# A change to a kernel

A Trainium2 kernel in raw Bass for eight cores. Each change is traced through the code before it is run; then its result is given, and at the end why.

## The inputs

From the reference program:

~~~python
D_MODEL = 1024
BATCH = 8
SEQ = 2048
DEPTH = 1
DEC_BATCH = 128
DEC_SEQ = 4
HG_HEADS = 4
HG_DK = 128
HG_DV = 128
HG_WIDTH = HG_HEADS * HG_DK
GDN_HEADS = 4
GDN_DK = 128
GDN_DV = 128
GDN_QK = GDN_HEADS * GDN_DK
GDN_V = GDN_HEADS * GDN_DV
CONV_W = 4
CONV_CH = 2 * GDN_QK + GDN_V
MEM_LEN = 256
MEM_HEADS = 4
MEM_HD = 128
MEM_WIDTH = MEM_HEADS * MEM_HD
N_BRANCH = 3
FF_RAW = -(-8 * D_MODEL // 3)
FFN_HIDDEN = -(-FF_RAW // 256) * 256
IN_WIDTH = 4 * HG_WIDTH + CONV_CH + GDN_V + 2 * GDN_HEADS + MEM_WIDTH + N_BRANCH * D_MODEL
CHUNK = 64
EPS = 1e-6
F32 = jnp.float32
def setup_inputs(seed: int = 0) -> dict:
    key = jax.random.key(seed)
    ks = iter(jax.random.split(key, 32))
    def nrm(shape, scale):
        return jax.random.normal(next(ks), shape, F32) * scale
    def gain(shape):
        return 1.0 + nrm(shape, 0.05)
    a_log = jnp.log(jax.random.uniform(next(ks), (DEPTH, GDN_HEADS), F32, 1.0, 16.0))
    dtv = jnp.exp(jax.random.uniform(next(ks), (DEPTH, GDN_HEADS), F32,
                                     math.log(1e-3), math.log(1e-1)))
    dt_bias = dtv + jnp.log(-jnp.expm1(-dtv))
    return {
        "x_prompt": nrm((BATCH, SEQ, D_MODEL), 1.0),
        "x_sample": nrm((DEC_BATCH, DEC_SEQ, D_MODEL), 1.0),
        "mem_prompt": nrm((BATCH, MEM_LEN, D_MODEL), 1.0),
        "cache_mem_k": nrm((DEPTH, DEC_BATCH, MEM_LEN, MEM_HEADS, MEM_HD), 1.0),
        "cache_mem_v": nrm((DEPTH, DEC_BATCH, MEM_LEN, MEM_HEADS, MEM_HD), 1.0),
        "state_hgrn": nrm((DEPTH, DEC_BATCH, HG_HEADS, HG_DK, HG_DV), 0.5),
        "state_gdn": nrm((DEPTH, DEC_BATCH, GDN_HEADS, GDN_DK, GDN_DV), 0.1),
        "state_gdn_conv": nrm((DEPTH, DEC_BATCH, CONV_W - 1, CONV_CH), 1.0),
        "hg_lb_logits": nrm((DEPTH + 1, HG_WIDTH), 0.5),
        "g_pre_mix": gain((DEPTH, D_MODEL)),
        "w_in": nrm((DEPTH, D_MODEL, IN_WIDTH), D_MODEL ** -0.5),
        "w_conv": nrm((DEPTH, CONV_W, CONV_CH), 0.5),
        "a_log": a_log,
        "dt_bias": dt_bias,
        "g_hg_out": gain((DEPTH, HG_WIDTH)),
        "g_gdn_out": gain((DEPTH, GDN_DV)),
        "g_mem": gain((DEPTH, D_MODEL)),
        "w_mem_kv": nrm((DEPTH, D_MODEL, 2 * MEM_WIDTH), D_MODEL ** -0.5),
        "w_br_hg": nrm((DEPTH, HG_WIDTH, D_MODEL), HG_WIDTH ** -0.5),
        "w_br_gdn": nrm((DEPTH, GDN_V, D_MODEL), GDN_V ** -0.5),
        "w_br_mem": nrm((DEPTH, MEM_WIDTH, D_MODEL), MEM_WIDTH ** -0.5),
        "w_out": nrm((DEPTH, D_MODEL, D_MODEL), D_MODEL ** -0.5),
        "g_post_mix": gain((DEPTH, D_MODEL)),
        "g_pre_ffn": gain((DEPTH, D_MODEL)),
        "w_ffn_in": nrm((DEPTH, D_MODEL, 2 * FFN_HIDDEN), D_MODEL ** -0.5),
        "w_ffn_out": nrm((DEPTH, FFN_HIDDEN, D_MODEL), FFN_HIDDEN ** -0.5),
        "g_post_ffn": gain((DEPTH, D_MODEL)),
    }
~~~

## The kernel

This version passes the check below. Parts that the changes do not touch are left out, as marked.

~~~python
import numpy as np
import ml_dtypes
import concourse.bass as bass
import concourse.mybir as mybir
from concourse.ap import AP
from concourse.bass_utils import run_bass_kernel_spmd
F32 = mybir.dt.float32
BF16 = mybir.dt.bfloat16
AF = mybir.ActivationFunctionType
ALU = mybir.AluOpType
NCORES = 8
D = 1024
SEQ = 2048
# ... lines 14 to 23 left out
SB_TOP = 229344
# ... lines 25 to 92 left out
class Eng:
# ... lines 94 to 101 left out
    def up(self, signal):
        stage = signal.split("_")[0] + "_" + self.name
        self.total[stage] = self.total.get(stage, 0) + 1
        if self.dry:
            sem, at = self.counts.setdefault(signal, (stage, []))
            assert sem == stage, signal
            at.append(self.total[stage])
        return self.sems[stage]
    def wait_ge(self, signal, val):
        if self.dry or val <= 0:
            return
        sem = signal
        if signal in self.counts:
            sem, at = self.counts[signal]
            val = at[val - 1]
        else:
            assert signal in self.sems or "ld" in signal or "st" in signal, signal
        if val > self.seen.get(sem, 0):
            self.h.wait_ge(self.sems[sem], val)
            self.seen[sem] = val
# ... lines 122 to 129 left out
class Mem:
    def __init__(self, nc, off):
        self.nc = nc
        self.off = off
        self.n = 0
    def __call__(self, name, shape, dtype):
        per = 2 if dtype == BF16 else 4
        for s in shape[1:]:
            per *= s
        off = (self.off + 31) // 32 * 32
        assert off + per <= SB_TOP, "SBUF overflow: %s (%d bytes at %d)" % (name, per, off)
        self.off = off + per
        return self.nc.alloc_sbuf_tensor_at(name, list(shape), dtype, offset=off)
def emit_program(counts, dry):
    nc = bass.Bass("TRN2", target_bir_lowering=False)
    S = Sems(nc)
# ... lines 146 to 163 left out
    w_out = din("w_out", [D, D])
    g_post_mix = din("g_post_mix", [D])
    w_ffn_in = din("w_ffn_in", [22, 128, 8, 2, 128])
# ... lines 167 to 187 left out
    sb = Mem(nc, SB_BASE)
    cst = sb("cst", [128, NCONST], BF16)
    vec = sb("vec", [128, NVEC], F32)
    rows = sb("rows", [128, 16], F32)
    OFF_W = 28000
    assert sb.off <= OFF_W, sb.off
# ... lines 194 to 239 left out
    def norm_sp(e, pre, bufs, tiles):
        for t, (src, rows, _) in enumerate(tiles):
            e.wait_ge(pre + "xs", t - 2)
            e.h.dma_start(out=bufs[0][t % 3][0:rows, :], in_=src).then_inc(S["%sld%d" % (pre, t % 3)], 16)
    def norm_act(e, pre, bufs, tiles):
# ... lines 245 to 247 left out
        for r in range(n + 1):
            if r >= 1:
# ... lines 250 to 259 left out
                e.h.activation(out=xs[t % 3][0:rows, :], in_=xb[t % 3][0:rows, :], func=AF.Copy,
# ... lines 261 to 266 left out
    def norm_pe(e, pre, bufs, tiles):
        e.wait_ge("ld_cst", 16)
        for t, (_, rows, _) in enumerate(tiles):
# ... lines 270 to 276 left out
    def norm_dve(e, pre, bufs, tiles, gname, dst):
        e.h.memset(bufs[3][:, :], 0.0).then_inc(e.up(pre + "st0"), 1)
        for t, (_, rows, tok0) in enumerate(tiles):
# ... lines 280 to 283 left out
    x_tiles = [(x_prompt[128 * t:128 * t + 128, :], 128, 128 * t) for t in range(16)] + [(x_sample[:, :], 64, SEQ)]
    m_tiles = [(mem_prompt[128 * t:128 * t + 128, :], 128, 128 * t) for t in range(2)]
    sb = Mem(nc, OFF_W)
    wgd = sb("wgd", [128, 8, 2056], BF16)
    whg = sb("whg", [128, 8, 2048], BF16)
    off_dead = sb.off
# ... lines 290 to 298 left out
    off_live = sb.off
# ... lines 300 to 353 left out
    ohs_2 = [sb("ohs%d" % i, [128, 512], BF16) for i in two]
    cvo = Mem(nc, off_dead + 48 * 256)("cvo", [64, 1536], F32)
    OFF_SMP = sb.off
# ... lines 357 to 367 left out
    OFF_SMP_END = sb.off
# ... lines 369 to 451 left out
    def loop_setup_pool(e):
        for i, (c0, c1) in enumerate(WG_COLS):
            e.h.dma_start(out=wgd[:, :, c0:c1], in_=w_in_v[:, :, 2048 + c0:2048 + c1]).then_inc(S["ld_wgd%d" % i], 16)
        for i, (c0, c1) in enumerate(WH_COLS):
# ... lines 456 to 561 left out
    def place_act(e, n, g):
# ... lines 563 to 570 left out
        if n == 16:
            h.activation(out=cx[:, 4 * g:4 * g + 4, :, 3:7],
                         in_=h4(b, 64).rearrange("p c (i t) -> p c i t", i=NS), func=AF.Copy).then_inc(e.up("a_cx"), 1)
        else:
            if n == 15:
                h.activation(out=ccv[:, 4 * g:4 * g + 4, :], in_=h4(b, 128)[:, :, 125:128],
                             func=AF.Copy).then_inc(e.up("a_ccv"), 1)
            h.activation(out=cext[:, 4 * g:4 * g + 4, 3:131], in_=h4(b, 128), func=AF.Copy).then_inc(e.up("a_cx"), 1)
# ... lines 579 to 581 left out
        for half in range(2):
# ... lines 583 to 686 left out
    def a_act(e, n):
# ... lines 688 to 694 left out
        if smp:
            for cb in range(3):
                e.wait_ge("a_pcv", cb + 1)
                h.activation(out=cvo[:, cb * 512:(cb + 1) * 512], in_=bank("cv%d" % cb, n)[0:64, :],
                             func=AF.Copy).then_inc(e.up("a_cvo"), 1)
# ... lines 700 to 705 left out
        h.activation(out=gcol[0:W, :], in_=bank("gt", n)[0:W, 0:12], func=AF.Copy).then_inc(e.up("a_gc"), 1)
# ... lines 707 to 932 left out
    def b_act(e, n):
# ... lines 934 to 939 left out
        h.activation(out=NT[0:T, :, 0:T], in_=PSB[3][0:T, 0:512].rearrange("p (h t) -> p h t", h=4)[:, :, 0:T],
                     func=AF.Copy).then_inc(e.up("b_NT"), 1)
        yield
        cur = 0
        for k in range(1, K):
            yield
            nxt = 1 - cur
            if k < K - 1:
                e.wait_ge("b_lt", 5 * n + k)
                h.activation(out=Tn[nxt][0:T, :, 0:T], in_=h4(PS[4 - k % 2], T, T), func=AF.Copy).then_inc(e.up("b_Tc"), 1)
            e.wait_ge("b_lp", 6 * n + k)
            h.activation(out=(PT_s if smp else PTb[nxt])[0:T, :, 0:T], in_=h4(PS[3 + k % 2], T, T), func=AF.Copy).then_inc(e.up("b_Pc"), 1)
# ... lines 952 to 954 left out
        h.activation(out=(nwT_s if smp else nwT)[:, :, 0:T], in_=h4(PS[7], T), func=AF.Copy,
# ... lines 956 to 960 left out
        h.activation(out=vnew[0:T, :, :], in_=h4(PS[7], 128, T), func=AF.Copy).then_inc(e.up("b_vn"), 1)
# ... lines 962 to 965 left out
        h.activation(out=gSbf[:, :, :], in_=gS32[:, :, :], func=AF.Copy).then_inc(e.up("b_Sbf"), 1)
# ... lines 967 to 1053 left out
    def p_act(e, n):
# ... lines 1055 to 1061 left out
        h.activation(out=of(hv_2, n)[0:W, :], in_=bank("hv", n)[0:W, :], func=AF.Copy).then_inc(e.up("p_v"), 1)
# ... lines 1063 to 1163 left out
        for half in range(2):
# ... lines 1165 to 1189 left out
    def k_act(e, n):
# ... lines 1191 to 1197 left out
        h.activation(out=(ktok_s if smp else ktok)[0:T, :, :], in_=PSB[BANK["hk", n]][0:T, 0:512].rearrange("p (h d) -> p h d", h=4),
                     func=AF.Copy).then_inc(e.up("k_ktok"), 1)
# ... lines 1200 to 1203 left out
        for b in range(2):
            e.wait_ge("k_S2", 2 * n + b + 1)
            h.activation(out=hSbf[:, :, :], in_=hS32[:, :, :], func=AF.Copy).then_inc(e.up("k_Sb"), 1)
# ... lines 1207 to 1293 left out
    wbr = Mem(nc, OFF_W)("wbr", [128, 3, 4, D], BF16)
    wq = Mem(nc, OFF_W + 24576)("wmq", [128, 8, 512], BF16)
    wg = [Mem(nc, 60896 + 6144 * fc if fc < 6 else 131552 + 6144 * (fc - 6))("wgate%d" % fc, [128, 8, 3, 128], BF16)
# ... lines 1297 to 1299 left out
    mrgT = Mem(nc, OFF_MRG)("mrgT", [128, 8, NTOK], BF16)
    sb = Mem(nc, OFF_MRG)
    memnT = sb("memnT", [128, 8, MEM], BF16)
    mxs = [sb("mxs%d" % i, [128, D], BF16) for i in range(2)]
    wkv = Mem(nc, 112128)("wkv", [128, 8, 1024], BF16)
    mnst = Mem(nc, 128512)("mnst", [128, 96], F32)
    sb = Mem(nc, 131552)
    m_bufs = ([sb("mxt%d" % i, [128, D], F32) for i in range(2)], mxs, mxs, mnst)
    OFF_STREAM = 143840
    sb = Mem(nc, OFF_STREAM)
# ... lines 1310 to 1314 left out
    OFF_ST = sb.off
    gS0 = sb("gS0", [128, 4, 4, 128], F32)
    hS0 = sb("hS0", [128, 4, 4, 128], F32)
    OFF_SB = sb.off
    S0bf = sb("S0bf", [128, 4, 4, 128], BF16)
    OFF_VM = sb.off
    gvnm = sb("gvnm", [64, 4, 512], BF16)
    hvm = sb("hvm", [64, 4, 512], BF16)
    Vc = Mem(nc, OFF_ST)("mVc", [128, 4, 2, 512], BF16)
    KcT = Mem(nc, OFF_ST + 8192)("mKcT", [128, 4, 4, 256], BF16)
    Kc = Mem(nc, OFF_SB)("mKc", [128, 4, 2, 512], BF16)
    kvo = Mem(nc, OFF_VM)("mkvo", [128, 2, 2, 512], F32)
    Pv = Mem(nc, OFF_VM + 4096)("mPv", [16, 4, 256], BF16)
    qz = Mem(nc, OFF_VM + 6144)("mqz", [128, 4, 16, 16], BF16)
# ... lines 1329 to 1341 left out
    OFF_VN = sb.off
    vnT = sb("vnT", [128, 4, 64], BF16)
    OFF_OS = sb.off
# ... lines 1345 to 1348 left out
    ogS = Mem(nc, OFF_VN)("ogS", [128, 256], BF16)
    ohS = Mem(nc, OFF_OS)("ohS", [128, 256], BF16)
    ETv = sb("mETv", [128, 4, 2, 16], BF16)
    omemS = sb("omemS", [128, 4, 64], BF16)
    assert sb.off <= OFF_SMP, (sb.off, OFF_SMP)
# ... lines 1354 to 1400 left out
    def kv_pool(e):
# ... lines 1402 to 1412 left out
        for b, wsrc in enumerate((w_br_hg, w_br_gdn, w_br_mem)):
# ... lines 1414 to 1437 left out
    def kv_act(e):
# ... lines 1439 to 1444 left out
        for hd in range(4):
            e.wait_ge("m_pk", hd + 1)
            h.activation(out=KT[:, hd, :], in_=PS[hd % 2][:, 0:MEM], func=AF.Copy).then_inc(e.up("m_kt"), 1)
        for mt in range(2):
            for kv in range(2):
                e.wait_ge("m_pkv", 2 * mt + kv + 1)
                h.activation(out=kvo[:, kv, mt, :], in_=PS[2 + kv][:, :], func=AF.Copy).then_inc(e.up("m_kvo"), 1)
# ... lines 1452 to 1546 left out
    def merge_out_act(e, i):
        t0, W = gw(i // 8)
        e.wait_ge("g_ad", 2 * i + 2)
        e.h.activation(out=mrgT[:, i % 8, t0:t0 + W], in_=acc[i % 2][:, 0:W], func=AF.Copy, scale=0.5).then_inc(e.up("g_mo"), 1)
# ... lines 1551 to 1640 left out
    def mem_act(e, g):
        h = e.h
        for heads in mem_steps(g):
            for hd, j, r in heads:
                if r == 0:
                    e.wait_ge("m_q", j + 1)
                    e.wait_ge("m_s", j - 1)
                    h.activation(out=mqT[j % 2][:, :], in_=mb("q", j)[:, 0:256], func=AF.Copy,
# ... lines 1649 to 1657 left out
                if r == 5:
                    e.wait_ge("m_tr", j + 1)
                    e.wait_ge("m_o", j - 1)
                    h.activation(out=ET[j % 2][:, :, :].rearrange("p c t -> p (c t)"), in_=mbb("t", j)[:, 0:512],
                                 func=AF.Copy).then_inc(e.up("m_ET"), 1)
# ... lines 1663 to 1706 left out
    def hst_act(e, u):
        h = e.h
        for r in range(10):
            if r < 2:
                e.wait_ge("ld_hs", 16 * (u + 1))
                e.wait_ge("bs_o", u)
                for ii in (2 * r, 2 * r + 1):
                    h.activation(out=S0bf[:, ii, :, :], in_=hS0[:, ii, :, :], func=AF.Copy).then_inc(e.up("ks_c"), 1)
            elif r < 4:
# ... lines 1716 to 1721 left out
                for ii in (2 * r - 4, 2 * r - 3):
                    i = 4 * u + ii
                    h.activation(out=hvm[0:64, ii, :], in_=hv_2[2][0:64, :], func=AF.Copy,
                                 scale=bmf[0:64, i:i + 1]).then_inc(e.up("ks_vm"), 1)
            elif r == 4:
                e.wait_ge("ks_o", u + 1)
                h.activation(out=oSh[:, :, 16 * u:16 * u + 16], in_=mb("ho", u)[:, 0:64].rearrange("p (h t) -> p h t", h=4),
                             func=AF.Copy).then_inc(e.up("ks_oc"), 1)
# ... lines 1730 to 1792 left out
    def gst_act(e, u):
# ... lines 1794 to 1796 left out
        for r in range(13):
            if r < 2:
                e.wait_ge("ld_gs", 16 * (u + 1))
                e.wait_ge("ks_o", u + 1)
                for ii in (2 * r, 2 * r + 1):
                    h.activation(out=S0bf[:, ii, :, :], in_=gS0[:, ii, :, :], func=AF.Copy).then_inc(e.up("bs_c"), 1)
            elif r == 3:
                e.wait_ge("bs_u", u + 1)
                e.wait_ge("m_z", 3)
                h.activation(out=vnT[:, :, 16 * u:16 * u + 16], in_=mb("gu", u)[:, 0:64].rearrange("p (h t) -> p h t", h=4),
                             func=AF.Copy).then_inc(e.up("bs_vt"), 1)
            elif 5 <= r < 7:
                e.wait_ge("bs_tr", u + 1)
                e.wait_ge("bs_S", 4 * u)
                for ii in (2 * r - 10, 2 * r - 9):
                    i = 4 * u + ii
                    h.activation(out=gvnm[0:64, ii, :], in_=mbb("gt", u)[0:64, 0:512], func=AF.Copy,
                                 scale=bmf[0:64, i:i + 1]).then_inc(e.up("bs_vm"), 1)
            elif r == 8:
                e.wait_ge("bs_o", u + 1)
                h.activation(out=oSg[:, :, 16 * u:16 * u + 16], in_=mb("go", u)[:, 0:64].rearrange("p (h t) -> p h t", h=4),
                             func=AF.Copy).then_inc(e.up("bs_oc"), 1)
# ... lines 1819 to 1835 left out
        for r in range(13):
            if 1 <= r < 5:
                i = 4 * u + r - 1
                e.wait_ge("bs_c", i + 1)
                h.tensor_tensor(out=gS0[:, r - 1, :, :], in0=gS0[:, r - 1, :, :],
                                in1=AP(eGbc_s, 4 * i + 3, [[256, 128], [64, 4], [0, 128]]),
                                op=ALU.mult).then_inc(e.up("bs_m"), 1)
            yield
    def nrm_pe(e):
        h = e.h
        b = muse(e, "qs", 0)
        e.wait_ge("ld_xns", 16)
        for hd in range(4):
            for k in range(8):
                ins = h.matmul(b[:, hd * 64:hd * 64 + 64], lhsT=wq[:, k, hd * 128:(hd + 1) * 128], rhs=xnS[:, k, :],
                               start=(k == 0), stop=(k == 7))
        ins.then_inc(e.up("v_q"), 1)
        yield
        b = muse(e, "gn", 0)
        e.wait_ge("n_sg", 1)
        h.matmul(b[:, 0:256], lhsT=ones, rhs=sqS[:, :], start=True, stop=False)
        h.matmul(b[:, 0:256], lhsT=ones, rhs=sqq_2[2][:, :], start=False, stop=True).then_inc(e.up("n_mg"), 1)
        yield
        b = muse(e, "hn", 0)
        e.wait_ge("n_sh", 1)
        h.matmul(b[:, 0:256], lhsT=ones, rhs=sqS[:, :]).then_inc(e.up("n_mh"), 1)
        yield
    def nrm_act(e):
        h = e.h
        flat = lambda t: t[:, :, :].rearrange("p h t -> p (h t)")
        e.wait_ge("v_q", 1)
        e.wait_ge("v_z", 1)
        for ii in range(4):
            h.activation(out=AP(qz, ii * 20, [[1024, 128], [256, 4], [64, 4], [1, 4]]),
                         in_=mb("qs", 0)[:, 0:256].rearrange("p (h q t) -> p h q t", h=4, q=4)[:, :, :, 4 * ii:4 * ii + 4],
                         func=AF.Copy, scale=-SC).then_inc(e.up("v_qz"), 1)
        e.wait_ge("bs_oc", 4)
        h.activation(out=sqS[:, :], in_=flat(oSg), func=AF.Square, scale=1.0 / OSC).then_inc(e.up("n_sg"), 1)
        yield
        e.wait_ge("n_mg", 1)
        h.activation(out=sqS[:, :], in_=flat(oSh), func=AF.Square).then_inc(e.up("n_sh"), 1)
        h.activation(out=lnvS[:, :], in_=mb("gn", 0)[:, 0:256], func=AF.Ln, scale=OSC * OSC / 128,
                     bias=512.0 * EPS * EPS).then_inc(e.up("n_lg"), 1)
        e.wait_ge("n_lg", 1)
        h.activation(out=lnvS[:, :], in_=lnvS[:, :], func=AF.Exp, scale=-0.5).then_inc(e.up("n_eg"), 1)
        e.wait_ge("n_mh", 1)
        e.wait_ge("n_og", 1)
        h.activation(out=lnvS[:, :], in_=mb("hn", 0)[:, 0:256], func=AF.Ln, scale=1.0 / 128, bias=EPS).then_inc(e.up("n_lh"), 1)
        e.wait_ge("n_lh", 1)
        h.activation(out=lnvS[:, :], in_=lnvS[:, :], func=AF.Exp, scale=-0.5).then_inc(e.up("n_eh"), 1)
        yield
        yield
    def nrm_dve(e):
        h = e.h
        flat = lambda t: t[:, :, :].rearrange("p h t -> p (h t)")
        yield
        e.wait_ge("n_eg", 1)
        h.tensor_tensor(out=lnvS[:, :], in0=flat(oSg), in1=lnvS[:, :], op=ALU.mult).then_inc(e.up("n_g1"), 1)
        e.wait_ge("n_g1", 1)
        h.scalar_tensor_tensor(out=ogS[:, :], in0=lnvS[:, :], scalar=vc("gghalf"), in1=flat(zsg_2[2]),
                               op0=ALU.mult, op1=ALU.mult).then_inc(e.up("n_og"), 1)
        yield
        e.wait_ge("n_eh", 1)
        h.tensor_tensor(out=lnvS[:, :], in0=flat(oSh), in1=lnvS[:, :], op=ALU.mult).then_inc(e.up("n_h1"), 1)
        e.wait_ge("n_h1", 1)
        h.tensor_tensor(out=ohS[:, :], in0=lnvS[:, :], in1=thg_2[2][:, :], op=ALU.mult).then_inc(e.up("n_oh"), 1)
        yield
    def cache_pool(e, u):
        h = e.h
        def load_k(u):
            h.dma_start(out=Kc[:, :, :, :], in_=ck_v[:, 4 * u:4 * u + 4, :, :]).then_inc(S["ld_kc"], 16)
        if u == 0:
            e.wait_ge("ks_u", 16)
            h.memset(qz[:, :, :, :], 0.0).then_inc(e.up("v_z"), 1)
            e.wait_ge("bs_S", 16)
            load_k(0)
            e.wait_ge("st_gs", 64)
        e.wait_ge("v_o", u)
        h.dma_start(out=Vc[:, :, :, :], in_=cv_v[:, 4 * u:4 * u + 4, :, :]).then_inc(S["ld_vc"], 16)
        for s in range(22):
# ... lines 1916 to 1921 stand in the diff
        for s in range(22):
            if 8 <= s < 12:
                i = 4 * u + s - 8
                muse(e, "kt", i)
                e.wait_ge("ld_kc", 16 * (u + 1))
                for hd in range(4):
                    for c in range(2):
                        ins = h.transpose(out=mbb("kt", i)[:, hd * 256 + c * 128:hd * 256 + c * 128 + 128],
                                          in_=Kc[:, s - 8, c, hd * 128:(hd + 1) * 128], identity=ident)
                ins.then_inc(e.up("v_tr"), 1)
            if s == 13:
                e.wait_ge("v_kc", 4 * u + 4)
                e.wait_ge("v_qz", 4)
                for p in range(2):
                    b = muse(e, "sc%d" % p, u)
                    for hl in range(2):
                        hd = 2 * p + hl
                        for ii in range(4):
                            ins = h.matmul(b[0:16, hl * 256:(hl + 1) * 256], lhsT=qz[:, hd, 4 * u + ii, :],
                                           rhs=KcT[:, ii, hd, :], start=(ii == 0), stop=(ii == 3))
                    ins.then_inc(e.up("v_s"), 1)
            if s == 17:
                muse(e, "pt", u)
                e.wait_ge("v_P", u + 1)
                for hd in range(4):
                    for c in range(2):
                        ins = h.transpose(out=mbb("pt", u)[:, hd * 32 + c * 16:hd * 32 + c * 16 + 16],
                                          in_=Pv[0:16, hd, c * 128:(c + 1) * 128], identity=C("ident", 16, 16))
                ins.then_inc(e.up("v_pt"), 1)
            if s == 20:
                b = muse(e, "vo", u)
                e.wait_ge("ld_vc", 16 * (u + 1))
                e.wait_ge("v_ET", u + 1)
                for hd in range(4):
                    for ii in range(4):
                        for c in range(2):
                            ins = h.matmul(b[:, hd * 16 + 4 * ii:hd * 16 + 4 * ii + 4], lhsT=Vc[:, ii, c, hd * 128:(hd + 1) * 128],
                                           rhs=ETv[:, hd, c, 4 * ii:4 * ii + 4], start=(c == 0), stop=(c == 1))
                ins.then_inc(e.up("v_o"), 1)
            yield
    def cache_act(e, u):
        h = e.h
        for s in range(22):
            if 9 <= s < 13:
                i = 4 * u + s - 9
                e.wait_ge("v_tr", i + 1)
                e.wait_ge("v_s", 2 * u)
                if u == 0:
                    e.wait_ge("st_hs", 64)
                h.activation(out=KcT[:, s - 9, :, :].rearrange("p h m -> p (h m)"), in_=mbb("kt", i)[:, 0:1024],
                             func=AF.Copy).then_inc(e.up("v_kc"), 1)
            if s == 15:
                e.wait_ge("v_mn", 2 * u + 2)
                e.wait_ge("v_pt", u)
                e.wait_ge("m_z", 2)
                for hd in range(4):
                    c0 = 4 * u + hd
                    h.activation(out=Pv[0:16, hd, :], in_=mb("sc%d" % (hd // 2), u)[0:16, (hd % 2) * 256:(hd % 2) * 256 + 256],
                                 func=AF.Exp, scale=-1.0, bias=sden[0:16, 16 + c0:17 + c0],
                                 accum_out=sden[0:16, c0:c0 + 1]).then_inc(e.up("v_ex"), 1)
            if s == 18:
                e.wait_ge("v_pt", u + 1)
                e.wait_ge("v_o", u)
                h.activation(out=ETv[:, :, :, :].rearrange("p h c t -> p (h c t)"), in_=mbb("pt", u)[:, 0:128],
                             func=AF.Copy).then_inc(e.up("v_ET"), 1)
            yield
    def cache_dve(e, u):
        h = e.h
        for s in range(22):
            if s == 14:
                for p in range(2):
                    c0 = 16 + 4 * u + 2 * p
                    e.wait_ge("v_s", 2 * u + p + 1)
                    e.wait_ge("m_z", 2)
                    h.tensor_reduce(out=sden[0:16, c0:c0 + 2], in_=mb("sc%d" % p, u)[0:16, :].rearrange("p (c m) -> p c m", c=2),
                                    axis=mybir.AxisListType.X, op=ALU.min).then_inc(e.up("v_mn"), 1)
            if s == 16:
                e.wait_ge("v_ex", 4 * u + 4)
                h.reciprocal(out=sden[0:16, 32 + 4 * u:36 + 4 * u], in_=sden[0:16, 4 * u:4 * u + 4]).then_inc(e.up("v_rc"), 1)
                e.wait_ge("v_rc", u + 1)
                h.tensor_tensor(out=Pv[0:16, :, :], in0=Pv[0:16, :, :], in1=bc_free(sden[0:16, 32 + 4 * u:36 + 4 * u], 256),
                                op=ALU.mult).then_inc(e.up("v_P"), 1)
            if s == 21:
                e.wait_ge("v_o", u + 1)
                h.tensor_copy(out=omemS[:, :, 16 * u:16 * u + 16],
                              in_=mb("vo", u)[:, 0:64].rearrange("p (h t) -> p h t", h=4)).then_inc(e.up("v_om"), 1)
            yield
    def nothing(e, *_):
        return
        yield
    def groups(e, merge, mem, hst, gst, nrm, cache):
        weave(mem(e, 0))
        for g in range(9):
            parts = [merge(e, g)]
            if g < 7:
                parts.append(mem(e, g + 1))
            if g < 4:
                parts.append(hst(e, g))
                parts.append(gst(e, g))
            elif g < 8:
                if g == 4:
                    parts.append(nrm(e))
                parts.append(cache(e, g - 4))
            weave(*parts[1:], parts[0])
    OFF_H = OFF_W
    OFF_H_END = OFF_H + 17 * 4096
    assert OFF_H_END <= OFF_MRG
    OFF_HNT = SB_TOP - 33792
# ... lines 2030 to 2036 stand in the diff
    ojk = sb("ojk", [128, D], BF16)
    ojunk = sb("ojunk", [128, 512], BF16)
    ohs = [sb("ohs%d" % i, [128, D], BF16) for i in range(2)]
    ostat = sb("ostat", [128, 100], F32)
    assert sb.off <= OFF_ST
    def merge_done(e):
        e.wait_ge("g_mo", 72)
# ... lines 2044 to 2060 stand in the diff
        for t, (src, rows, _) in enumerate(x_tiles):
            e.wait_ge("o_h", t - 1)
            e.h.dma_start(out=oxt[t % 2][0:rows, :], in_=src).then_inc(S["ld_ox%d" % (t % 2)], 16)
            if t >= 2:
                e.h.dma_start(out=h_d[128 * t - 256:128 * t - 128, :], in_=hall[:, t - 2, :]).then_inc(S["st_h"], 16)
        e.wait_ge("o_h", 17)
        e.h.dma_start(out=h_d[15 * 128:16 * 128, :], in_=hall[:, 15, :]).then_inc(S["st_h"], 16)
        e.h.dma_start(out=h_d[16 * 128:16 * 128 + 64, :], in_=hall[0:64, 16, :]).then_inc(S["st_h"], 16)
    def out_pe(e):
        h = e.h
        merge_done(e)
        e.wait_ge("ld_wo", 128)
        for r in range(19):
            if r < 17:
                _, rows, tok0 = x_tiles[r]
                for half in range(2):
                    i = 2 * r + half
# ... lines 2078 to 2084 stand in the diff
                rows = x_tiles[t][1]
                e.wait_ge("o_hs", t + 1)
                e.wait_ge("o_hn", t - 1)
                for k in range(8):
                    ins = h.transpose(out=PSB[4 + t % 2][:, k * 128:k * 128 + rows],
                                      in_=ohs[t % 2][0:rows, k * 128:(k + 1) * 128], identity=C("ident", rows, rows))
                ins.then_inc(e.up("o_tr"), 1)
    def out_act(e):
        h = e.h
        merge_done(e)
        e.wait_ge("o_st0", 1)
        for r in range(18):
            if r < 17:
                rows = x_tiles[r][1]
                for half in range(2):
                    i = 2 * r + half
                    e.wait_ge("o_pm", i + 1)
                    e.wait_ge("o_sq", i)
                    h.activation(out=ojunk[0:rows, :], in_=PS[i % 4][0:rows, :], func=AF.Square,
                                 accum_out=ostat[0:rows, i:i + 1]).then_inc(e.up("o_sq"), 1)
                e.wait_ge("o_sum", r + 1)
                h.activation(out=ostat[0:rows, 40 + r:41 + r], in_=ostat[0:rows, 40 + r:41 + r], func=AF.Ln,
                             scale=1.0 / D, bias=EPS).then_inc(e.up("o_r1"), 1)
                e.wait_ge("o_r1", r + 1)
                h.activation(out=ostat[0:rows, 40 + r:41 + r], in_=ostat[0:rows, 40 + r:41 + r], func=AF.Exp,
                             scale=-0.5).then_inc(e.up("o_rs"), 1)
            if r >= 1:
                t = r - 1
                rows = x_tiles[t][1]
                e.wait_ge("o_h", t + 1)
                h.activation(out=ojk[0:rows, :], in_=hall[0:rows, t, :], func=AF.Square,
                             accum_out=ostat[0:rows, 60 + t:61 + t]).then_inc(e.up("o_s2"), 1)
                e.wait_ge("o_s2", t + 1)
                h.activation(out=ostat[0:rows, 80 + t:81 + t], in_=ostat[0:rows, 60 + t:61 + t], func=AF.Ln,
                             scale=1.0 / D, bias=EPS).then_inc(e.up("o_r2"), 1)
# ... lines 2120 to 2129 stand in the diff
        h.memset(ostat[:, :], 0.0).then_inc(e.up("o_st0"), 1)
        e.wait_ge("ld_gpm", 16)
        for r in range(19):
            if r < 17:
                rows = x_tiles[r][1]
                e.wait_ge("o_sq", 2 * r + 2)
                h.tensor_tensor(out=ostat[0:rows, 40 + r:41 + r], in0=ostat[0:rows, 2 * r:2 * r + 1],
                                in1=ostat[0:rows, 2 * r + 1:2 * r + 2], op=ALU.add).then_inc(e.up("o_sum"), 1)
                e.wait_ge("o_rs", r + 1)
                for half in range(2):
                    h.scalar_tensor_tensor(out=hall[0:rows, r, half * 512:(half + 1) * 512],
                                           in0=PS[(2 * r + half) % 4][0:rows, :], scalar=ostat[0:rows, 40 + r:41 + r],
                                           in1=gpm[0:rows, half * 512:(half + 1) * 512], op0=ALU.mult,
                                           op1=ALU.mult).then_inc(e.up("o_gm"), 1)
            if r >= 2:
                t = r - 2
                _, rows, tok0 = x_tiles[t]
                e.wait_ge("o_tr", t + 1)
# ... lines 2148 to 2167 stand in the diff
        e.wait_ge("st_h", 16 * 17)
# ... lines 2169 to 2175 stand in the diff
            h.dma_start(out=wfo[:, j, :], in_=w_ffn_out[128 * j:128 * j + 128, :]).then_inc(S["ld_wfo"], 16)
        for t in range(17):
            rows = x_tiles[t][1]
            e.wait_ge("f_yg", 2 * t + 2)
            e.wait_ge("ld_hx%d" % (t % 2), 16 * (t // 2 + 1))
            h.tensor_tensor(out=fyt[t % 2][0:rows, :], in0=fyt[t % 2][0:rows, :], in1=fhx[t % 2][0:rows, :],
                            op=ALU.add).then_inc(e.up("f_y"), 1)
    def ffn_sp(e):
        out_done(e)
        e.h.dma_start(out=gpf[:, :], in_=g_post_ffn.partition_broadcast(128)).then_inc(S["ld_gpf"], 16)
        for t in range(2):
            e.h.dma_start(out=fhx[t][:, :], in_=h_d[128 * t:128 * t + 128, :]).then_inc(S["ld_hx%d" % t], 16)
        for t in range(17):
            e.wait_ge("f_y", t + 1)
            dst = y_prompt[128 * t:128 * t + 128, :] if t < 16 else y_sample[:, :]
            e.h.dma_start(out=dst, in_=fyt[t % 2][0:x_tiles[t][1], :]).then_inc(S["st_y%d" % (t % 2)], 16)
            if t + 2 < 17:
                rows = x_tiles[t + 2][1]
                e.h.dma_start(out=fhx[t % 2][0:rows, :],
                              in_=h_d[128 * (t + 2):128 * (t + 2) + rows, :]).then_inc(S["ld_hx%d" % (t % 2)], 16)
        e.wait_ge("st_y0", 16 * 9)
        e.wait_ge("st_y1", 16 * 8)
    def ffn_pe(e):
        h = e.h
        out_done(e)
        i = 0
        for j in range(22):
            wb = wfi[j % 3]
            e.wait_ge("ld_wfi%d" % (j % 3), 16 * (j // 3 + 1))
            for (s0, W) in TGS:
                par = i % 2
                e.wait_ge("f_s2", i - 1)
                for k in range(8):
                    ins = h.matmul(PS[2 * par][:, 0:W], lhsT=wb[:, k, 0, :], rhs=hnT[:, k, s0:s0 + W],
                                   start=(k == 0), stop=(k == 7))
                ins.then_inc(e.up("f_g"), 1)
                e.wait_ge("f_a", i - 1)
                for k in range(8):
                    ins = h.matmul(PS[2 * par + 1][:, 0:W], lhsT=wb[:, k, 1, :], rhs=hnT[:, k, s0:s0 + W],
                                   start=(k == 0), stop=(k == 7))
                ins.then_inc(e.up("f_u"), 1)
                i += 1
        e.wait_ge("ld_wfo", 16 * 22)
        for t in range(17):
            rows = x_tiles[t][1]
            if t == 16:
                e.wait_ge("f_a", i)
            else:
                e.wait_ge("f_a", i - 4 + t // 4)
            for half in range(2):
                e.wait_ge("f_yg", 2 * (t - 2) + half + 1)
                for j in range(22):
                    ins = h.matmul(PS[4 + 2 * (t % 2) + half][0:rows, :], lhsT=actT[:, j, 128 * t:128 * t + rows],
                                   rhs=wfo[:, j, half * 512:(half + 1) * 512], start=(j == 0), stop=(j == 21))
                ins.then_inc(e.up("f_o"), 1)
    def ffn_act(e):
        h = e.h
        out_done(e)
        i = 0
        for j in range(22):
            for (s0, W) in TGS:
                e.wait_ge("f_g", i + 1)
                e.wait_ge("f_s2", i)
                h.activation(out=fth[:, 0:W], in_=PS[2 * (i % 2)][:, 0:W], func=AF.Tanh, scale=0.5).then_inc(e.up("f_th"), 1)
                i += 1
        for t in range(17):
            rows = x_tiles[t][1]
            e.wait_ge("f_st0", t + 1)
            for half in range(2):
                e.wait_ge("f_o", 2 * t + half + 1)
                e.wait_ge("f_sq", 2 * t + half)
                h.activation(out=fjunk[0:rows, :], in_=PS[4 + 2 * (t % 2) + half][0:rows, :], func=AF.Square,
                             accum_out=fstat[0:rows, half:half + 1]).then_inc(e.up("f_sq"), 1)
            e.wait_ge("f_sum", t + 1)
            h.activation(out=fstat[0:rows, 3:4], in_=fstat[0:rows, 2:3], func=AF.Ln, scale=1.0 / D,
                         bias=EPS).then_inc(e.up("f_ln"), 1)
            e.wait_ge("f_ln", t + 1)
            h.activation(out=fstat[0:rows, 3:4], in_=fstat[0:rows, 3:4], func=AF.Exp, scale=-0.5).then_inc(e.up("f_rs"), 1)
    def ffn_dve(e):
        h = e.h
        out_done(e)
        i = 0
        for j in range(22):
            for (s0, W) in TGS:
                par = i % 2
                e.wait_ge("f_th", i + 1)
                e.wait_ge("f_a", i)
                h.scalar_tensor_tensor(out=s2[:, 0:W], in0=fth[:, 0:W], scalar=1.0, in1=PS[2 * par][:, 0:W],
                                       op0=ALU.add, op1=ALU.mult).then_inc(e.up("f_s2"), 1)
                e.wait_ge("f_u", i + 1)
                e.wait_ge("f_s2", i + 1)
                h.scalar_tensor_tensor(out=actT[:, j, s0:s0 + W], in0=s2[:, 0:W], scalar=0.5, in1=PS[2 * par + 1][:, 0:W],
                                       op0=ALU.mult, op1=ALU.mult).then_inc(e.up("f_a"), 1)
                i += 1
        e.wait_ge("ld_gpf", 16)
        for t in range(17):
            rows = x_tiles[t][1]
            e.wait_ge("f_yg", 2 * t)
            e.wait_ge("f_rs", t)
            h.memset(fstat[:, :], 0.0).then_inc(e.up("f_st0"), 1)
            e.wait_ge("f_sq", 2 * t + 2)
            h.tensor_tensor(out=fstat[0:rows, 2:3], in0=fstat[0:rows, 0:1], in1=fstat[0:rows, 1:2],
                            op=ALU.add).then_inc(e.up("f_sum"), 1)
            e.wait_ge("f_rs", t + 1)
            if t >= 2:
                e.wait_ge("st_y%d" % (t % 2), 16 * (t // 2))
            for half in range(2):
                h.scalar_tensor_tensor(out=fyt[t % 2][0:rows, half * 512:(half + 1) * 512],
                                       in0=PS[4 + 2 * (t % 2) + half][0:rows, :], scalar=fstat[0:rows, 3:4],
                                       in1=gpf[0:rows, half * 512:(half + 1) * 512], op0=ALU.mult,
                                       op1=ALU.mult).then_inc(e.up("f_yg"), 1)
    with nc.Block() as block_:
        @block_.tensor
        def _(h):
            e = Eng(h, "pe", S, counts, dry)
            loop_setup_pe(e)
            loop(e, a_pe, b_pe, p_pe, k_pe)
            kv_pe(e)
            groups(e, merge_pe, mem_pe, hst_pe, gst_pe, nrm_pe, cache_pe)
            out_pe(e)
            ffn_pe(e)
        @block_.scalar
        def _(h):
            e = Eng(h, "act", S, counts, dry)
            setup_act(e)
            loop_setup_act(e)
            loop(e, a_act, b_act, p_act, k_act)
            kv_act(e)
            groups(e, merge_act, mem_act, hst_act, gst_act, nrm_act, cache_act)
            out_act(e)
            ffn_act(e)
        @block_.vector
        def _(h):
            e = Eng(h, "dve", S, counts, dry)
            loop_setup_dve(e)
            loop(e, a_dve, b_dve, p_dve, k_dve)
            kv_dve(e)
            groups(e, merge_dve, mem_dve, hst_dve, gst_dve, nrm_dve, cache_dve)
            out_dve(e)
            ffn_dve(e)
        @block_.gpsimd
        def _(h):
            e = Eng(h, "pool", S, counts, dry)
            loop_setup_pool(e)
# ... lines 2320 to 2326 stand in the diff
        def _(h):
            e = Eng(h, "sp", S, counts, dry)
            setup_sp(e)
            loop_setup_sp(e)
            loop_sp(e)
            mg_sp(e)
            out_sp(e)
            ffn_sp(e)
    return nc
def build_program():
    counts = {}
    emit_program(counts, True)
    return emit_program(counts, False)
_PROG = []
def _get_prog():
    if not _PROG:
        _PROG.append(build_program())
    return _PROG[0]
def pack_vecs(inputs):
    v = np.zeros((128, NVEC_IN), np.float32)
    def put(name, a):
        a = np.asarray(a, dtype=np.float32)
        v[0:a.shape[1], VC[name]:VC[name] + a.shape[0]] = a.T
    put("g_pre_mix", inputs["g_pre_mix"][0].reshape(8, 128))
    put("g_mem", inputs["g_mem"][0].reshape(8, 128))
    put("g_hg", inputs["g_hg_out"][0].reshape(4, 128))
    put("g_gdn", inputs["g_gdn_out"][0].reshape(1, 128))
    put("l0", inputs["hg_lb_logits"][0].reshape(4, 128))
    put("l1", inputs["hg_lb_logits"][1].reshape(4, 128))
    put("g_pre_ffn", inputs["g_pre_ffn"][0].reshape(8, 128))
    put("w_conv", inputs["w_conv"][0].reshape(48, 128))
    return v
def pack_ffn_in(w):
    return w.reshape(8, 128, 2, 22, 128).transpose(3, 1, 0, 2, 4)
def pack_gate(w):
    return w[:, 4616:7688].reshape(8, 128, 3, 8, 128).transpose(3, 1, 0, 2, 4)
def kernel(**inputs):
    nc = _get_prog()
    f = lambda a: np.ascontiguousarray(np.asarray(a, dtype=np.float32))
    inputs = {k: np.asarray(v) for k, v in inputs.items()}
    vecs = pack_vecs(inputs)
    w_ffn_in = f(pack_ffn_in(inputs["w_ffn_in"][0]))
    w_gate = f(pack_gate(inputs["w_in"][0]))
    rows = np.zeros(16, np.float32)
    rows[0:4] = inputs["dt_bias"][0]
    rows[8:12] = inputs["a_log"][0]
    in_maps = []
    for c in range(NCORES):
        sl = slice(NS * c, NS * c + NS)
        m = {
            "x_prompt": f(inputs["x_prompt"][c]),
            "x_sample": f(inputs["x_sample"][sl]).reshape(NS * TS, D),
            "mem_prompt": f(inputs["mem_prompt"][c]),
            "cache_mem_k": f(inputs["cache_mem_k"][0, sl]).reshape(NS, MEM, 512),
            "cache_mem_v": f(inputs["cache_mem_v"][0, sl]).reshape(NS, MEM, 512),
            "state_hgrn": f(inputs["state_hgrn"][0, sl]),
            "state_gdn": f(inputs["state_gdn"][0, sl]),
            "state_gdn_conv": f(inputs["state_gdn_conv"][0, sl]),
            "vecs": vecs,
            "w_in": f(inputs["w_in"][0]),
            "w_mem_kv": f(inputs["w_mem_kv"][0]),
            "w_br_hg": f(inputs["w_br_hg"][0]),
            "w_br_gdn": f(inputs["w_br_gdn"][0]),
            "w_br_mem": f(inputs["w_br_mem"][0]),
            "w_out": f(inputs["w_out"][0]),
            "g_post_mix": f(inputs["g_post_mix"][0]),
            "w_ffn_in": w_ffn_in,
            "w_gate": w_gate,
            "w_ffn_out": f(inputs["w_ffn_out"][0]),
            "g_post_ffn": f(inputs["g_post_ffn"][0]),
            "consts": CONST_ARR,
            "rows": rows,
        }
        in_maps.append(m)
    res = run_bass_kernel_spmd(nc, in_maps, core_ids=list(range(NCORES)))
    R = res.results
    yp = np.stack([R[c]["y_prompt"] for c in range(NCORES)], 0)
    ys = np.concatenate([R[c]["y_sample"].reshape(NS, TS, D) for c in range(NCORES)], 0)
    mk = np.stack([R[c]["new_mem_k"].reshape(MEM, 4, 128) for c in range(NCORES)], 0)[None]
    mv = np.stack([R[c]["new_mem_v"].reshape(MEM, 4, 128) for c in range(NCORES)], 0)[None]
# ... lines 2407 to 2413 left out
~~~

## The check

Each version is built for the chip and then run in the instruction-level simulator with its race detector on. The run must end, and the outputs must be finite and agree with the reference within bounds. A version can fail by a data race, a semaphore race, a deadlock, NaN or inf, wrong values, a read of memory that it has not written, or a refusal by the build. The simulator fills memory that was never written with NaN and refuses most reads of bytes that still belong to an earlier tile.

## Change 1, to the kernel above

~~~diff
--- before.py
+++ after.py
@@ -1916,6 +1916,11 @@
             if s == 13 and u < 3:
                 e.wait_ge("v_tr", 4 * u + 4)
                 load_k(u + 1)
+            if s == 14 and u == 3:
+                e.wait_ge("v_tr", 16)
+                e.wait_ge("v_s", 8)
+                for k in range(8):
+                    h.dma_start(out=wo_2[k // 4][:, k % 4, :], in_=w_out[128 * k:128 * k + 128, :]).then_inc(S["ld_wo"], 16)
             yield
     def cache_pe(e, u):
         h = e.h
@@ -2030,7 +2035,7 @@
     h_d = nc.dram_tensor("h_spill", [17 * 128, D], F32).ap()
     hall = Mem(nc, OFF_H)("hall", [128, 17, D], F32)
     hnT = Mem(nc, OFF_HNT)("hnT", [128, 8, NTOK], BF16)
-    wo = Mem(nc, OFF_ST)("wo", [128, 8, D], BF16)
+    wo_2 = [Mem(nc, OFF_ST + 8192)("wo0", [128, 4, D], BF16), Mem(nc, OFF_SB)("wo1", [128, 4, D], BF16)]
     sb = Mem(nc, OFF_STREAM)
     gpm = sb("gpm", [128, D], F32)
     oxt = [sb("oxt%d" % i, [128, D], F32) for i in range(2)]
@@ -2044,17 +2049,14 @@
     def out_pool(e):
         h = e.h
         merge_done(e)
+        for j in range(2):
+            h.dma_start(out=wfi[j][:, :, :, :], in_=w_ffn_in[j]).then_inc(S["ld_wfi%d" % j], 16)
         for t in range(17):
             rows = x_tiles[t][1]
             e.wait_ge("o_gm", 2 * t + 2)
             e.wait_ge("ld_ox%d" % (t % 2), 16 * (t // 2 + 1))
             h.tensor_tensor(out=hall[0:rows, t, :], in0=hall[0:rows, t, :], in1=oxt[t % 2][0:rows, :],
                             op=ALU.add).then_inc(e.up("o_h"), 1)
-    def out_load_pool(e):
-        e.wait_ge("v_o", 4)
-        e.wait_ge("v_s", 8)
-        for k in range(8):
-            e.h.dma_start(out=wo[:, k, :], in_=w_out.rearrange("(k p) c -> p k c", p=128)[:, k, :]).then_inc(S["ld_wo"], 16)
     def out_sp(e):
         merge_done(e)
         e.h.dma_start(out=gpm[:, :], in_=g_post_mix.partition_broadcast(128)).then_inc(S["ld_gpm"], 16)
@@ -2078,7 +2080,7 @@
                     e.wait_ge("o_gm", i - 3)
                     for k in range(8):
                         ins = h.matmul(PS[i % 4][0:rows, :], lhsT=mrgT[:, k, tok0:tok0 + rows],
-                                       rhs=wo[:, k, half * 512:(half + 1) * 512], start=(k == 0), stop=(k == 7))
+                                       rhs=wo_2[k // 4][:, k % 4, half * 512:(half + 1) * 512], start=(k == 0), stop=(k == 7))
                     ins.then_inc(e.up("o_pm"), 1)
             if r >= 2:
                 t = r - 2
@@ -2120,10 +2122,6 @@
                 e.wait_ge("o_r2", t + 1)
                 h.activation(out=ostat[0:rows, 80 + t:81 + t], in_=ostat[0:rows, 80 + t:81 + t], func=AF.Exp,
                              scale=-0.5).then_inc(e.up("o_rt"), 1)
-                e.wait_ge("o_rt", t + 1)
-                e.wait_ge("o_tr", t - 1)
-                h.activation(out=ohs[t % 2][0:rows, :], in_=hall[0:rows, t, :], func=AF.Copy,
-                             scale=ostat[0:rows, 80 + t:81 + t]).then_inc(e.up("o_hs"), 1)
     def out_dve(e):
         h = e.h
         merge_done(e)
@@ -2148,20 +2146,28 @@
                 src = PSB[4 + t % 2][:, 0:1024].rearrange("p (k t) -> p k t", k=8)[:, :, 0:rows]
                 h.tensor_tensor(out=hnT[:, :, tok0:tok0 + rows], in0=src, in1=bc_free(vc("g_pre_ffn", 0, 8), rows),
                                 op=ALU.mult).then_inc(e.up("o_hn"), 1)
+            if 1 <= r < 18:
+                t = r - 1
+                rows = x_tiles[t][1]
+                e.wait_ge("o_rt", t + 1)
+                e.wait_ge("o_tr", t - 1)
+                h.tensor_scalar(out=ohs[t % 2][0:rows, :], in0=hall[0:rows, t, :], scalar1=ostat[0:rows, 80 + t:81 + t],
+                                scalar2=None, op0=ALU.mult).then_inc(e.up("o_hs"), 1)
     TGS = [(0, 512), (512, 512), (1024, 512), (1536, 512), (2048, 64)]
     sb = Mem(nc, OFF_H)
     wfo = sb("wfo", [128, 22, D], BF16)
     actT = sb("actT", [128, 22, NTOK], BF16)
-    wfi = [sb("wfi%d" % i, [128, 8, 2, 128], BF16) for i in range(3)]
-    s2 = sb("fs2", [128, 512], F32)
+    wfi = [Mem(nc, off)("wfi%d" % i, [128, 8, 2, 128], BF16) for i, off in enumerate((166016, 190432, 170112))]
+    sb = Mem(nc, 174208)
     gpf = sb("gpf", [128, D], F32)
     fth = sb("fth", [128, 512], F32)
     fyt = [sb("fyt%d" % i, [128, D], F32) for i in range(2)]
-    assert sb.off <= OFF_HNT
+    assert sb.off <= 190432
     sb = Mem(nc, SB_BASE)
     fhx = [sb("fhx%d" % i, [128, D], F32) for i in range(2)]
     fjunk = sb("fjunk", [128, 512], BF16)
     fstat = sb("fstat", [128, 8], F32)
+    s2 = sb("fs2", [128, 512], F32)
     assert sb.off <= OFF_H
     def out_done(e):
         e.wait_ge("o_hn", 17)
@@ -2169,7 +2175,7 @@
     def ffn_pool(e):
         h = e.h
         out_done(e)
-        for j in range(22):
+        for j in range(2, 22):
             e.wait_ge("f_u", 5 * (j - 2))
             h.dma_start(out=wfi[j % 3][:, :, :, :], in_=w_ffn_in[j]).then_inc(S["ld_wfi%d" % (j % 3)], 16)
         for j in range(22):
@@ -2320,7 +2326,6 @@
             loop(e, a_pool, none, p_pool, none)
             kv_pool(e)
             groups(e, merge_pool, nothing, hst_pool, gst_pool, nothing, cache_pool)
-            out_load_pool(e)
             out_pool(e)
             ffn_pool(e)
         @block_.sync
~~~

### Trace

1. The hunks in order.
 - `cache_pool`: at `s == 14 and u == 3`, eight DMAs into `wo_2`, semaphore `ld_wo`.
 - `wo` becomes two 8192-byte halves, at `OFF_ST + 8192` and `OFF_SB`.
 - `out_pool`: loads `wfi[0]` and `wfi[1]` after `merge_done`; `out_load_pool` and its waits `v_o` 4 and `v_s` 8 go.
 - `out_pe`: rhs is `wo_2[k // 4][:, k % 4, ...]`.
 - `out_act`: loses the `ohs` write and waits `o_rt`, `o_tr`.
 - `out_dve`: gains that write, for `1 <= r < 18`.
 - FFN layout: `wfi` at 166016, 190432, 170112; `gpf`, `fth`, `fyt` from 174208; `s2` moves to the `SB_BASE` area.
 - `ffn_pool` starts at j = 2; the call to `out_load_pool` goes.

2. Bytes under `wo_2`. `gS0` and `hS0` take 4*4*128*4 = 8192 each, so `OFF_SB` = `OFF_ST` + 16384. `wo0` covers [OFF_ST+8192, OFF_ST+16384), exactly `KcT` (4*4*256*2 = 8192). `wo1` covers [OFF_SB, OFF_SB+8192), exactly `Kc` (4*2*512*2). `Vc`, at `OFF_ST`, is not touched by the early load.

3. Can the early load overwrite live keys? `Kc` is last read by the transposes of i = 15, which raise `v_tr` to 16. `KcT` is last read by the score matmuls of u = 3, which give `v_s` 7 and 8. The lines `e.wait_ge("v_tr", 16)` and `e.wait_ge("v_s", 8)` precede the DMAs. `load_k(3)` landed before that, since PE waits `ld_kc` 64. The old `hS0` bytes had `st_hs` 64 waited for by ACT before the first `KcT` write, and `v_s` follows `v_kc`. Both halves are free.

4. Could the wait inside the weave block Pool for ever? PE raises `v_s` 8 at its s = 13, needing `v_kc` 16 (ACT, s = 12) and `v_qz` 4. Pool waits at s = 14, after issuing its companion steps up to 13. PE at 13 would have to need a later Pool merge step for a cycle; the printed lines show none. `weave` and the merge bodies are left out, so no cycle can be shown.

5. Who fills `wo_2` before PE reads? Eight DMAs of 16 give `ld_wo` 128, and `out_pe` waits 128. Row block k goes to half k // 4, slot k % 4, and the matmul uses the same pair. The DMA casts fp32 to bf16 from the gpsimd queue, which the Trainium skill's DMA page gives as the engine for casts.

6. Addresses of `wfi`. Gate slots 6 and 7 start at 131552 and end at 143840 = `OFF_STREAM`; `mrgT` is 8*2112*2 = 33792 bytes ending at 131552 if it starts at 97760, where gate slot 5 ends (60896 + 36864). `actT` ends at 28000 + 45056 + 92928 = 165984, below 166016. `wfi0` is [166016, 170112), `wfi2` [170112, 174208), `wfi1` [190432, 194528); `hnT` starts at 229344 − 33792 = 195552. `gpf`, `fth` and two `fyt` end at 174208 + 4096 + 2048 + 8192 = 188544 ≤ 190432. FFN buffers are disjoint.

7. Do the early `wfi` loads hit `wo_2` or out-phase buffers? Out-phase stream buffers end at 143840 + 4096 + 8192 + 2048 + 1024 + 4096 + 400 = 163696, below 166016. `OFF_ST` depends on lines 1310 to 1314, left out. The constant 190432 equals `OFF_ST` + 24576, the end of `wo1`, when `OFF_ST` = 165856; that offset is 22016 = 43 * 512 past `OFF_STREAM`, a natural sum. Then `wfi1` is exactly `hvm`, and `wfi0` lies inside `Vc` (165856 to 174048), ahead of `wo0`. `wfi2` would overlap `wo0` by 160 bytes, but it is loaded only after `out_done`. No printed line contradicts this placement; a larger `OFF_ST` would collide.

8. The lost `v_o` 4. Does `wfi0` race with the last `Vc` reads, and `wfi1` with `Pv` and `qz`? Both loads follow `merge_done`, which waits `g_mo` 72. The 72nd ACT write waits `g_ad` 144, which needs the merge of g = 8, whose PE matmuls stand in program order after `cache_pe` of u = 3. The TensorE page states that matmuls complete in program order, so `v_o`, `v_pt` and `v_s` reads are finished. DVE's `Pv` write precedes `v_pt`. The removed wait is covered by this chain.

9. DVE takes over `ohs`. At r = 1, t = 0: `o_rt` 1 is needed. ACT at its r = 1 needs `o_h` 1, which Pool gives after `o_gm` 2 from DVE r = 0; ACT's own `o_sum` 2 comes from DVE r = 1 before the new block. No cycle. At r = 8: DVE waits `o_tr` 7 for t = 6; PE at r = 8 needs `o_hs` 7, issued by DVE at r = 7. PE's tile 8 matmuls need at most `o_gm` 14, from r ≤ 6. At r = 17, t = 16 waits `o_rt` 17, which ACT gives in its last trip. At r = 18 DVE waits `o_tr` 17, with `o_hs` 17 already issued.

10. Hazards of that write. The slot t % 2 was read by transpose t − 2, whose count is t − 1: that is the wait. `hall` tile t is written by Pool before `o_h` t+1, waited for by ACT before `o_rt`. The scalar `ostat[80+t]` is ordered by `o_rt`. A tensor_scalar with an fp32 [P,1] scalar, SBUF to bf16 SBUF, is legal. `o_hs` now counts on the DVE stage semaphore in the dry run too, so PE's mapped wait follows.

11. FFN counts. The first loads raise `ld_wfi0` and `ld_wfi1` to 16, matching PE's j = 0 and 1. `ffn_pool` at j = 2 waits 0 and fills slot 2; j = 3 waits `f_u` 5, when slot 0 is read; j = 21 waits 95, and the j = 18 reads ended at 95. Counts hold.

12. `s2` now sits after `fhx` (8192), `fjunk` (1024) and `fstat` (32): end at `SB_BASE` + 11296, needing `SB_BASE` ≤ 16704. `SB_BASE` is left out; a base of 16384 gives 27680, inside 28000. The constants underneath are last read by the transposes and the `g_pre_ffn` multiply, both before `o_hn` 17, which DVE waits for in `out_done`.

13. Weighing: nothing is shown to fail. Residual risk lies in the hidden `OFF_ST`, `SB_BASE` and the weave. The riskiest new access is the `wfi` load over `Vc`, `Pv` and `qz`, closed by `e.wait_ge("g_mo", 72)`. The forecast is that the version passes.

Verdict before the run: it passes the check (chance of passing: 80 in 100).

### Result

The version passed the check. It also gave the right result on a Trainium2 chip.

## Why change 1 passed

A near version deadlocked:

~~~text
DeadlockException: Deadlock detected!
simulate(): machine quiescent with 5 timeline(s) still parked — deadlock:
  Core 0: DVE waits for ACT, ACT waits for DVE.
  Core 0: DVE is stuck at I-23608 (EventSemaphore, just before kernel.py:2136): o_act (Sem198) is 6 and must be >= 11. ACT I-19933 (Activation, kernel.py:2108) would add 1, but comes 1 instruction after I-19932, where ACT is stuck; 112 more instructions would add to it.
[cut]
~~~

From that version to this one:

~~~diff
--- before.py
+++ after.py
@@ -2129,11 +2129,4 @@
         e.wait_ge("ld_gpm", 16)
         for r in range(19):
-            if 1 <= r < 18:
-                t = r - 1
-                rows = x_tiles[t][1]
-                e.wait_ge("o_rt", t + 1)
-                e.wait_ge("o_tr", t - 1)
-                h.tensor_scalar(out=ohs[t % 2][0:rows, :], in0=hall[0:rows, t, :], scalar1=ostat[0:rows, 80 + t:81 + t],
-                                scalar2=None, op0=ALU.mult).then_inc(e.up("o_hs"), 1)
             if r < 17:
                 rows = x_tiles[r][1]
@@ -2154,4 +2147,11 @@
                 h.tensor_tensor(out=hnT[:, :, tok0:tok0 + rows], in0=src, in1=bc_free(vc("g_pre_ffn", 0, 8), rows),
                                 op=ALU.mult).then_inc(e.up("o_hn"), 1)
+            if 1 <= r < 18:
+                t = r - 1
+                rows = x_tiles[t][1]
+                e.wait_ge("o_rt", t + 1)
+                e.wait_ge("o_tr", t - 1)
+                h.tensor_scalar(out=ohs[t % 2][0:rows, :], in0=hall[0:rows, t, :], scalar1=ostat[0:rows, 80 + t:81 + t],
+                                scalar2=None, op0=ALU.mult).then_inc(e.up("o_hs"), 1)
     TGS = [(0, 512), (512, 512), (1024, 512), (1536, 512), (2048, 64)]
     sb = Mem(nc, OFF_H)
~~~

The place most easily broken is the order of work on DVE inside `out_dve`. ACT now only prepares the scalar; DVE writes `ohs`. For t = r − 1 the new block waits `e.wait_ge("o_rt", t + 1)`. ACT issues that tile's `o_rt` in trip r, but only after the first half of the same trip, which, for r < 17, has `e.wait_ge("o_sum", r + 1)`. DVE itself raises `o_sum` r + 1, in the `if r < 17:` block of trip r.

In this version that block stands before the new one, so `o_sum` r + 1 is already issued when DVE waits for `o_rt`. The near version had the same lines at the top of the loop. At r = 1 DVE then waited for `o_rt` 1 while ACT waited for `o_sum` 2, which stood later on DVE's queue.

The message agrees: `o_act` is 6 and must be >= 11. Trip 0 of ACT adds 4 to `o_act` (two `o_sq`, `o_r1`, `o_rs`), the two `o_sq` of trip 1 give 6, then `o_r1`, `o_rs`, `o_s2`, `o_r2`, `o_rt` give 11. ACT is parked just before `o_r1` of trip 1. The message shows the rule: an instruction that stands behind a stuck one on the same engine does not run.

The trace in hindsight. The forecast was right. Step 9 decided it: it names ACT's `o_sum` 2 and places it on DVE "before the new block", the pair that the near version reversed. Its count "PE's tile 8 matmuls need at most `o_gm` 14, from r ≤ 6" is right: for r = 8 the second half has i = 17, so `i - 3` asks 14. Step 4 rested on the left-out `weave` and merge bodies, step 7 on a guessed `OFF_ST`, step 12 on a guessed `SB_BASE`; step 8 rested on the left-out merge bodies that lead to `g_ad` 144. The result settles these doubts for this build: no deadlock, no overlap that the detector reports, and no failed assertion.

To carry over. When a step moves from one engine to another inside a software-pipelined loop, check that each wait it brings stands after every signal that the awaited engine needs from the new engine in that same trip before it raises the awaited count.
